# A change to a kernel

A Trainium2 kernel in Tile for eight cores. Each change is traced through the code before it is run; then its result is given, and at the end why.

## The inputs

From the reference program:

~~~python
D_MODEL = 1024
BATCH = 1
SEQ = 512
DEPTH = 1
ATTN_HEADS = 8
HEAD_DIM = 64
ATTN_WIDTH = ATTN_HEADS * HEAD_DIM
IDX_HEADS = 8
IDX_DIM = 64
TOPK_MAX = 256
Q_BLOCK = 128
POOL_WINDOWS = (2, 4, 8, 16)
POOL_GROUPS = len(POOL_WINDOWS)
POOL_WIDTH = D_MODEL - ATTN_WIDTH
POOL_GROUP_DIM = POOL_WIDTH // POOL_GROUPS
REL_BUCKETS = 32
REL_MAX_DIST = 128
N_GROUPS = 4
EXPERTS_PER_GROUP = 8
N_EXPERTS = N_GROUPS * EXPERTS_PER_GROUP
TOP_K_INNER = 2
D_EXPERT = 256
LN_EPS = 1e-5
DEEPNORM_ALPHA = (2 * DEPTH) ** 0.25
DEEPNORM_BETA = (8 * DEPTH) ** -0.25
Q_OFF = 0
K_OFF = Q_OFF + ATTN_WIDTH
V_OFF = K_OFF + ATTN_WIDTH
IQ_OFF = V_OFF + ATTN_WIDTH
IK_OFF = IQ_OFF + IDX_HEADS * IDX_DIM
IW_OFF = IK_OFF + IDX_DIM
P_OFF = IW_OFF + IDX_HEADS
IN_WIDTH = P_OFF + POOL_WIDTH
kernel_name = 'hybrid_dsa_pool_hmoe_deepnorm'
_drawn_inputs = setup_float32
def setup_float32(seed: int = 0) -> dict:
    key = jax.random.key(0)
    ks = jax.random.split(key, 17)
    nrm = lambda k, shape, s: jax.random.normal(k, shape, jnp.float32) * s
    col_scale = jnp.ones((IN_WIDTH,), jnp.float32).at[V_OFF:IQ_OFF].set(DEEPNORM_BETA)
    return {
        'x': nrm(ks[0], (BATCH, SEQ, D_MODEL), 1.0),
        'w_in': nrm(ks[1], (DEPTH, D_MODEL, IN_WIDTH), D_MODEL ** -0.5) * col_scale,
        'w_pool': nrm(ks[2], (DEPTH, POOL_GROUPS, POOL_GROUP_DIM, POOL_GROUP_DIM), POOL_GROUP_DIM ** -0.5),
        'pool_scale': 1.0 + nrm(ks[3], (DEPTH, POOL_WIDTH), 0.05),
        'w_out': nrm(ks[4], (DEPTH, D_MODEL, D_MODEL), D_MODEL ** -0.5) * DEEPNORM_BETA,
        'rel_bias': nrm(ks[5], (REL_BUCKETS, ATTN_HEADS), 0.5),
        'ln1_g': 1.0 + nrm(ks[6], (DEPTH, D_MODEL), 0.05),
        'ln1_b': nrm(ks[7], (DEPTH, D_MODEL), 0.02),
        'w_r1': nrm(ks[8], (DEPTH, D_MODEL, N_GROUPS), D_MODEL ** -0.5),
        'b_r1': nrm(ks[9], (DEPTH, N_GROUPS), 0.01),
        'w_r2': nrm(ks[10], (DEPTH, D_MODEL, N_EXPERTS), D_MODEL ** -0.5),
        'b_r2': nrm(ks[11], (DEPTH, N_EXPERTS), 0.01),
        'w_gate': nrm(ks[12], (DEPTH, N_EXPERTS, D_MODEL, D_EXPERT), D_MODEL ** -0.5),
        'w_up': nrm(ks[13], (DEPTH, N_EXPERTS, D_MODEL, D_EXPERT), D_MODEL ** -0.5),
        'w_down': nrm(ks[14], (DEPTH, N_EXPERTS, D_EXPERT, D_MODEL), D_EXPERT ** -0.5) * DEEPNORM_BETA,
        'ln2_g': 1.0 + nrm(ks[15], (DEPTH, D_MODEL), 0.05),
        'ln2_b': nrm(ks[16], (DEPTH, D_MODEL), 0.02),
    }
def setup_float32(seed=0):
    import zlib
    import numpy as np
    out = dict(_drawn_inputs(seed))
    spreads = {}
    factors = {'pool_scale': 3.225, 'rel_bias': 2.778, 'b_r1': 29.891, 'b_r2': 8.0, 'ln2_b': 2.861}
    for name, (base, spread) in spreads.items():
        noise = np.random.default_rng([zlib.crc32(name.encode()), seed]).standard_normal(out[name].shape)
        drawn = base * np.exp(spread * noise) if base else spread * noise
        out[name] = __import__('jax').numpy.asarray(drawn.astype(out[name].dtype))
    for name, factor in factors.items():
        out[name] = (out[name] * factor).astype(out[name].dtype)
    return out
def setup_inputs():
    return {k: jnp.asarray(v).astype(jnp.bfloat16) for k, v in setup_float32(0).items()}
~~~

## The kernel

This version passes the check below. Parts that the changes do not touch are left out, as marked.

~~~python
import math
from statistics import NormalDist
import ml_dtypes
import numpy as np
import concourse.bass as bass
from concourse import mybir
F = mybir.ActivationFunctionType
A = mybir.AluOpType
X = mybir.AxisListType.X
BF = mybir.dt.bfloat16
F32 = mybir.dt.float32
U32 = mybir.dt.uint32
I32 = mybir.dt.int32
ENG = mybir.EngineType
NEG = -1.0e30
LOW = -(2.0 ** 127)
ALPHA = 2.0 ** 0.25
EPS = 1e-5
GROUP = [list(range(8))]
CAP = 64
NIT = 4
def input_shard_spec():
    c = ("core_a", "core_b", "hbm")
    return {
        "x": (None, c, None),
        "w_gate": (None, c, None, None),
        "w_up": (None, c, None, None),
        "w_down": (None, c, None, None),
    }
def _rel_bucket(n):
    n = np.maximum(n, 0)
    nf = np.maximum(n, 1).astype(np.float32)
    large = 16 + (np.log(nf / np.float32(16)) / np.float32(math.log(8.0)) * np.float32(16)).astype(np.int32)
    large = np.minimum(large, 31)
    return np.where(n < 16, n, large)
def _consts():
# ... lines 37 to 45 left out
    iota = np.tile(np.arange(64, dtype=np.float32), (128, 1))
    strict -= 4096.0 * ident
    quad = np.tile(np.eye(32, dtype=np.float32), (4, 4)) / 1024.0
    cbf = np.concatenate([jrev, strict, quad], axis=1).astype(bf)
    thr = np.tile(np.arange(1, 9, dtype=np.float32) * CAP, (128, 1))
# ... lines 51 to 57 left out
    band = np.zeros((8, 128, 3, 128), np.float32)
# ... lines 59 to 86 left out
def kernel(tc, ins, outs):
    nc = tc.nc
    PE, V, S, G = nc.tensor, nc.vector, nc.scalar, nc.gpsimd
    id_np, cbf_np, cf_np, oh_np, band_np, caus_np, row_np = _consts()
    id_d = nc.inline_tensor(id_np, name="id_const")
    cbf_d = nc.inline_tensor(cbf_np, name="cbf_const")
    cf_d = nc.inline_tensor(cf_np, name="cf_const")
    oh_d = nc.inline_tensor(oh_np, name="oh_const")
    band_d = nc.inline_tensor(band_np, name="band_const")
    caus_d = nc.inline_tensor(caus_np, name="caus_const")
    row_d = nc.inline_tensor(row_np, name="row_const")
    tab_d = nc.dram_tensor("tab_scratch", [8, 1024], BF)
# ... lines 99 to 103 left out
        engines={ENG.PE, ENG.Activation, ENG.DVE, ENG.SP}
    ):
        def sb(name, shape, dt=BF, tag=None):
            return sp.tile(shape, dt, name=name, tag=tag or name)
        def ps(shape, dt=F32, tag="b"):
            return pp.tile(shape, dt, name="bank", tag=tag, bufs={"b": 3, "L": 4, "w": 1}[tag])
        wz = sb("wz", [128, 512])
        V.memset(wz[:], 0.0)
        p_warm = ps([128, 512], tag="w")
        def warm(n, w=256):
            for _ in range(n * 512 // w):
                PE.matmul(p_warm[:, 0:w], lhsT=wz[:, 0:128], rhs=wz[:, 0:w], start=True, stop=True)
# ... lines 116 to 122 left out
        cbf = sb("cbf", [128, 384])
# ... lines 124 to 131 left out
        band = sb("band", [128, 3, 128])
        bias = sb("bias", [128, 4, 512])
        w_o = sb("w_o", [128, 8, 1024])
        xr = sb("xr", [128, 512])
        wpl = sb("wpl", [64, 8, 128])
        pscale = sb("pscale", [128, 4])
# ... lines 138 to 144 left out
        def load(o, i, depth=3):
            d = nc.sync.dma_start(out=o, in_=i, allow_slow_non_contiguous=True)
            if len(loads) >= depth:
                tc.add_manual_dep(
                    d.ins, loads[-depth].ins.name,
                    mybir.DependencyInfo(mybir.DependencyClass.Sync, mybir.DependencyReason.DATA),
                    reason="bounded queue depth",
                )
            loads.append(d)
            return d
        V.memset(rbx[:], NEG)
        nc.sync.dma_start(out=xin[:], in_=xs_in[:, :])
        S.dma_start(out=idd[:], in_=id_d[:, :])
# ... lines 158 to 160 left out
        S.dma_start(out=ohc[:], in_=oh_d[:, :])
        S.dma_start(out=rbx[0:32, :], in_=ins["rel_bias"][:, :])
        S.preload_act_table(F.Exp)
        pid = nc.sync.partition_id()
# ... lines 165 to 182 left out
        onec = sb("onec", [128, 1], F32)
# ... lines 184 to 186 left out
        nhalf = sb("nhalf", [128, 1], F32)
# ... lines 188 to 219 left out
        ) as cc:
# ... lines 221 to 229 left out
            def iq_half(h):
                p_iq = ps([128, 2, 64], tag="L")
                for j in (2 * h, 2 * h + 1):
                    for k in range(8):
                        PE.matmul(p_iq[:, j - 2 * h, :], lhsT=w_iq[:, k, j * 128:(j + 1) * 128], rhs=xd[:, k, 0, :], start=(k == 0), stop=(k == 7))
                jj = slice(2 * h, 2 * h + 2)
                S.activation(iqblk[0:64, jj, 0:64], p_iq[0:64], F.Copy)
                V.tensor_copy(iqblk[64:128, jj, 64:128], p_iq[64:128])
# ... lines 238 to 251 left out
            for j in range(4):
                p_d = ps([128, 512], tag="L")
                PE.matmul(p_d[:], lhsT=iqblk[:, j, :], rhs=ikA[:], start=True, stop=True)
                if j % 2:
                    V.tensor_scalar(relu[:, j, :], p_d[:], 0.0, None, op0=A.max)
                else:
                    S.activation(relu[:, j, :], p_d[:], F.Relu)
            tab = sb("tab", [8, 1024])
            for hf in range(2):
                p_t = ps([8, 512])
                PE.matmul(p_t[:], lhsT=rbx[:], rhs=ohc[:, hf * 512:(hf + 1) * 512], start=True, stop=True)
                S.activation(tab[:, hf * 512:(hf + 1) * 512], p_t[:], F.Copy)
            S.dma_start(out=tab_d[:, :], in_=tab[:])
            off = 448 - pid * 64
            def toep(head0, nh, step):
                base = tab_d[head0:head0 + 1, bass.ds(off, 512)]
                return bass.AP(tensor=base.tensor, offset=base.offset, ap=[[1, 64], [step * 1024, nh], [1, 512]])
            wo_k = [4, 5, 6, 7, 0, 1, 2, 3]
            def wo_load(n):
                for _ in range(n):
                    k = wo_k.pop(0)
                    load(w_o[:, k, :], wout[:, k, :])
            wo_load(2)
            for a in range(2):
                load(bias[a * 64:(a + 1) * 64, :, :], toep(a, 4, 2))
            nc.sync.dma_start(out=cbf[:], in_=cbf_d[:, :])
            nc.sync.dma_start(out=band[:].rearrange("p a b -> p (a b)"), in_=band_d[bass.ds(pid, 1), :, :].rearrange("o p f -> (o p) f"))
            nc.sync.dma_start(out=wpl[:], in_=ins["w_pool"][0].rearrange("g (a c) d -> c (g a) d", a=2))
            nc.sync.dma_start(out=pscale[:], in_=ins["pool_scale"][0].rearrange("(g d) -> d g", d=128), allow_slow_non_contiguous=True)
            p_s = ps([128, 512])
            for j in range(4):
                PE.matmul(p_s[:], lhsT=wdiag[:, j, :], rhs=relu[:, j, :], start=(j == 0), stop=False, skip_group_check=True)
            st6 = sb("st6", [128, 6], F32)
            mv = sb("mv", [128, 2], F32)
            sig = sb("sig", [128, 1], F32)
            t = sb("t", [128, 1], F32)
            dn = sb("dn", [128, NIT], F32)
            V.bn_stats(st6[:], p_s[:])
            V.bn_aggr(mv[:], st6[:])
            G.tensor_tensor(sig[:], mv[:, 1:2], halfc[:], op=A.pow)
            G.tensor_scalar(pairm[:], dup, 1.0 / 1024.0, None, op0=A.mult)
            V.scalar_tensor_tensor(t[:], mv[:, 0:1], row[:, 0:1], row[:, 2:3], op0=A.mult, op1=A.add)
            cc.wait_inc(s_x, i2, acquire=[xA[:]])
            tok4 = (pidP % 2) * 256
            PE.matmul(p_s[:], lhsT=ident, rhs=caus[:], start=False, stop=True, skip_group_check=True)
            xb = sb("xb", [128, 512])
            S.activation(xb[:], p_s[:], F.Copy)
            p_k = ps([128, 256], tag="L")
            for k in range(8):
                PE.matmul(p_k[:], lhsT=wk[:, k, :], rhs=xA[:, k, bass.ds(tok4, 256)], start=(k == 0), stop=(k == 7))
            S.activation(ks[:], p_k[:], F.Copy)
            i3 = cc.remote_dma_broadcast_einops(kA[:], ks[:], remote_sem=s_k, repeat="R p f -> S p R f")
            p_q = ps([64, 512], tag="L")
            for k in range(8):
                PE.matmul(p_q[:], lhsT=wq[:, k, :], rhs=xA[:, k, :], start=(k == 0), stop=(k == 7))
            S.activation(qs[:], p_q[:], F.Copy, scale=0.125)
            i3q = cc.remote_dma_broadcast_einops(qA[:], qs[:], remote_sem=s_q, rearrange="R p (S f) -> S p R f")
            p_vu = ps([128, 4, 128])
            for tt in range(4):
                for k in range(8):
                    PE.matmul(p_vu[:, tt, :], lhsT=xA[:, k, tt * 128:(tt + 1) * 128], rhs=wvu[:, k, :, :].rearrange("p a f -> p (a f)"), start=(k == 0), stop=(k == 7))
            vs_done = S.activation(vs[:], p_vu[:, :, 0:64], F.Copy)
            S.activation(us[:], p_vu[:, :, 64:128], F.Copy)
            warm(3)
            i4 = cc.remote_dma_broadcast_einops(vA[:], vs[:].rearrange("p t f -> p (t f)"), remote_sem=s_v, repeat="R p f -> S p R f")
            def gated(d, gate):
                tc.add_manual_dep(
                    d.ins, gate.ins.name,
                    mybir.DependencyInfo(mybir.DependencyClass.Sync, mybir.DependencyReason.DATA),
                    reason="exchange first",
                )
            def gated_wo(n, gate):
                n0 = len(loads)
                wo_load(n)
                gated(loads[n0], gate)
            gated_wo(1, vs_done)
            junk = sb("junk", [128, 512])
            cnt = sb("cnt", [128, NIT + 1], F32)
            tm = sb("tm", [128, 1], F32)
            V.scalar_tensor_tensor(t[:], sig[:], row[:, 1:2], t[:], op0=A.mult, op1=A.add)
            V.tensor_scalar(dn[:], row[:, 4:4 + NIT], sig[:], None, op0=A.mult)
            for n in range(NIT):
                c = cnt[:, n:n + 1]
                V.tensor_scalar(junk[:], xb[:], t[:], 0.0, op0=A.is_ge, op1=A.add, accum_out=c)
                V.scalar_tensor_tensor(tm[:], dn[:, n:n + 1], -121.0, t[:], op0=A.mult, op1=A.add)
                V.scalar_tensor_tensor(t[:], c, dn[:, n:n + 1], tm[:], op0=A.mult, op1=A.add)
            ind = sb("ind", [128, 512], F32)
            m = sb("m", [128, 1], F32)
# ... lines 340 to 344 left out
            mb = sb("mb", [128, 512])
            bad = sb("bad", [128, 2], F32)
            V.tensor_scalar(ind[:], p_s[:], t[:], 0.0, op0=A.is_ge, op1=A.add, accum_out=c)
            V.scalar_tensor_tensor(y[:], ind[:], LOW, p_s[:], op0=A.mult, op1=A.add)
            V.tensor_tensor(m[:], row[:, 3:4], c, op=A.subtract)
            V.max(v8[:, 0:8], y[:])
            V.tensor_scalar(pen[:], row[:, 10:26], m[:], LOW, op0=A.is_ge, op1=A.mult)
            V.tensor_scalar(bad[:, 0:1], m[:], 16.5, None, op0=A.is_gt)
            V.scalar_tensor_tensor(v8b[:, 0:8], v8[:, 0:8], LOW / 2, pen[:, 0:8], op0=A.max, op1=A.add)
            V.scalar_tensor_tensor(bad[:, 1:2], m[:], -0.5, bad[:, 0:1], op0=A.is_lt, op1=A.add)
            V.match_replace(ind[:], v8b[:, 0:8], y[:], LOW)
            V.max(v8[:, 8:16], ind[:])
            V.scalar_tensor_tensor(v8b[:, 8:16], v8[:, 8:16], LOW / 2, pen[:, 8:16], op0=A.max, op1=A.add)
            V.match_replace(y[:], v8b[:, 8:16], ind[:], LOW)
            V.tensor_scalar(mb[:], y[:], -1.0e38, NEG, op0=A.is_gt, op1=A.mult)
            p_pl = ps([64, 4, 128])
            for o in range(4):
                PE.matmul(p_pl[:, o, :], lhsT=us[:, o, :], rhs=band[:, 0 if o == 0 else 1, :], start=True, stop=(o == 0))
                if o:
                    PE.matmul(p_pl[:, o, :], lhsT=us[:, o - 1, :], rhs=band[:, 2, :], start=False, stop=True)
            pls_done = S.activation(pls[:], p_pl[:].rearrange("p a b -> p (a b)"), F.Copy)
            p_fl = ps([1, 1])
            PE.matmul(p_fl[:], lhsT=bad[:, 1:2], rhs=onec[:], start=True, stop=True)
            fl = sb("fl", [1, 1], I32)
            S.activation(fl[:], p_fl[:], F.Copy)
            i5 = cc.remote_dma_broadcast_einops(plA[:], pls[:], remote_sem=s_pl, rearrange="R p (S f) -> S p R f")
            def small(o, i):
                nc.sync.dma_start(out=o, in_=i, allow_slow_non_contiguous=True)
            def spread(j, n):
                base = ins[n][0:1, :]
                if j < 2:
                    small(gb[:, j, :], bass.AP(tensor=base.tensor, offset=base.offset, ap=[[512, 2], [0, 64], [1, 512]]))
                else:
                    small(gq[:, j - 2, :], bass.AP(tensor=base.tensor, offset=base.offset, ap=[[256, 4], [0, 32], [1, 256]]))
            gated_wo(1, pls_done)
            small(cf[:], cf_d[:, :])
            small(br[:, 0:4], ins["b_r1"][:, :])
            small(br[:, 8:40], ins["b_r2"][:, :])
            wo_load(1)
            small(xr[0:64, :], xs_in[:, 0:512])
            wo_load(1)
            small(xr[64:128, :], xs_in[:, 512:1024])
            wo_load(1)
            spread(0, "ln1_g")
            wo_load(1)
            spread(1, "ln1_b")
            moe_loads = []
            for e in range(4):
                for m, n in ((0, "w_gate"), (1, "w_up")):
                    src = ins[n][0][e].rearrange("(k p) n -> p k n", p=128)
                    for h in range(2):
                        moe_loads.append((wgu[:, e, m, 4 * h:4 * h + 4], src[:, 4 * h:4 * h + 4]))
            for h in range(2):
                for e in range(4):
                    src = ins["w_down"][0][e].rearrange("(k p) n -> p k n", p=128)
                    moe_loads.append((wd[:, e, :, h * 512:(h + 1) * 512], src[:, :, h * 512:(h + 1) * 512]))
            def moe_load(n, gate=None):
                for _ in range(n):
                    d = load(*moe_loads.pop(0), depth=4)
                    if gate is not None:
                        gated(d, gate)
            moe_load(1)
            small(wr[:, :, 0:4], ins["w_r1"][0].rearrange("(k p) n -> p k n", p=128))
            moe_load(1)
            small(wr[:, :, 8:40], ins["w_r2"][0].rearrange("(k p) n -> p k n", p=128))
            moe_load(1)
            spread(2, "ln2_g")
            moe_load(1)
            spread(3, "ln2_b")
            moe_load(4)
            p_l = [ps([128, 512], tag="L") for _ in range(4)]
            for j in range(4):
                PE.matmul(p_l[j][:], lhsT=jrev, rhs=bias[:, j, :], start=True, stop=False, skip_group_check=True)
            cc.wait_inc(s_k, i3, acquire=[kA[:]])
            cc.wait_inc(s_q, i3q, acquire=[qA[:]])
            for a in range(2):
                pr = slice(a * 64, a * 64 + 64)
                S.activation(qblk[pr, :, a * 64:a * 64 + 64], qA[:].rearrange("p (j a) f -> p a j f", a=2)[:, a], F.Copy)
            for j in range(4):
                PE.matmul(p_l[j][:], lhsT=qblk[:, j, :], rhs=kA[:, 2 * j:2 * j + 2, :].rearrange("p t f -> p (t f)"), start=False, stop=True, skip_group_check=True)
            cc.wait_inc(s_v, i4, acquire=[vA[:]])
            cc.wait_inc(s_pl, i5, acquire=[plA[:]])
        catT = sb("catT", [128, 8, 64])
        fv = nc.values_load(fl[0:1, 0:1], engines=(ENG.DVE,), min_val=0, max_val=128)
        with tc.If(fv > 0):
            m8 = sb("m8", [128, 8], F32)
            V.tensor_copy(y[:], p_s[:])
            with tc.tile_critical(name="topk"):
                with V.Fori(0, 16):
                    V.max(m8[:], y[:])
                    V.match_replace(y[:], m8[:], y[:], LOW)
            V.tensor_scalar(mb[:], y[:], -1.0e38, NEG, op0=A.is_gt, op1=A.mult)
        lg = sb("lg", [128, 4, 512], F32)
        P = sb("P", [128, 4, 512])
# ... lines 439 to 442 left out
        PT = sb("PT", [128, 4, 4, 128])
        def soft1(j):
            V.tensor_tensor_reduce(lg[:, j, :], p_l[j][:], mb[:], -1.0, 3.0e38, A.add, A.min, nmax[:, j:j + 1])
            S.activation(P[:, j, :], lg[:, j, :], F.Exp, scale=-1.0, bias=nmax[:, j:j + 1], accum_out=den[:, j:j + 1])
        def soft2(j):
            V.reciprocal(rden[:, j:j + 1], den[:, j:j + 1])
            V.tensor_scalar(dg[:, j, :], ident, rden[:, j:j + 1], None, op0=A.mult)
        def trans(j):
            p_t = ps([128, 4, 128], tag="L")
            for tt in range(4):
                PE.matmul(p_t[:, tt, :], lhsT=P[:, j, tt * 128:(tt + 1) * 128], rhs=dg[:, j, :], start=True, stop=True)
            return p_t
        def evac(j, p_t, dve):
            if dve:
                V.tensor_copy(PT[:, j], p_t[:])
            else:
                S.activation(PT[:, j], p_t[:], F.Copy)
        def pv(j):
            p_av = ps([128, 64])
            for a in range(2):
                h = 2 * j + a
                for tt in range(4):
                    PE.matmul(p_av[a * 64:a * 64 + 64, :], lhsT=vA[:, h, tt * 64:(tt + 1) * 64], rhs=PT[:, j, tt, a * 64:a * 64 + 64], start=(tt == 0), stop=(tt == 3), skip_group_check=True)
            return p_av
        def cat(j, p_av):
            V.tensor_copy(catT[:, j, :], p_av[:])
        def oproj(j):
            for hf in range(2):
                PE.matmul(p_o[hf * 64:hf * 64 + 64, :], lhsT=catT[:, j, :], rhs=w_o[:, j, hf * 512:(hf + 1) * 512], start=False, stop=(j == 3), skip_group_check=True)
        soft1(0)
        soft1(1)
        warm(3)
        p_m = ps([128, 4, 64])
        pscf = sb("pscf", [128, 4], F32)
        S.activation(pscf[:], pscale[:], F.Copy)
        for g in range(4):
            for a in range(2):
                PE.matmul(p_m[:, g, :], lhsT=wpl[:, 2 * g + a, :], rhs=plA[:, 2 * g + a, :], start=(a == 0), stop=(a == 1))
        for g in range(4):
            S.activation(catT[:, 4 + g, :], p_m[:, g, :], F.Copy, scale=pscf[:, g:g + 1])
        soft1(2)
        soft2(0)
        warm(3)
        p0 = trans(0)
        warm(1)
        soft1(3)
        soft2(1)
        evac(0, p0, True)
        p1 = trans(1)
        p_o = ps([128, 512])
        for n, k in enumerate((4, 5, 6, 7)):
            for hf in range(2):
                PE.matmul(p_o[hf * 64:hf * 64 + 64, :], lhsT=catT[:, k, :], rhs=w_o[:, k, hf * 512:(hf + 1) * 512], start=(n == 0), stop=False, skip_group_check=True)
        a0 = pv(0)
        soft2(2)
        cat(0, a0)
        evac(1, p1, True)
        p2 = trans(2)
        oproj(0)
        warm(1)
        a1 = pv(1)
        evac(2, p2, False)
        soft2(3)
        cat(1, a1)
        p3 = trans(3)
        oproj(1)
        warm(1)
        a2 = pv(2)
        evac(3, p3, False)
        cat(2, a2)
        oproj(2)
        warm(1)
        a3 = pv(3)
        cat(3, a3)
        oproj(3)
        def ln_a(res, parts, w, mat, nm, wn=0):
            yy = sb("yy" + nm, [128, w], F32)
            sq = sb("sq" + nm, [128, w])
            n = len(parts)
            st = sb("st" + nm, [128, 2 * n], F32)
            p_st = ps([128, 2])
            warm(wn)
            PE.matmul(p_st[:], lhsT=onesf[:], rhs=epsr[:], start=True, stop=False)
            for h, p_y in enumerate(parts):
                hs = slice(h * w // n, (h + 1) * w // n)
                V.scalar_tensor_tensor(yy[:, hs], res[:, hs], ALPHA, p_y, op0=A.mult, op1=A.add, accum_out=st[:, 2 * h:2 * h + 1])
                S.activation(sq[:, hs], yy[:, hs], F.Square, accum_out=st[:, 2 * h + 1:2 * h + 2])
                PE.matmul(p_st[:], lhsT=mat, rhs=st[:, 2 * h:2 * h + 2], start=False, stop=(h == n - 1))
            return yy, p_st
        def ln_b(yy, p_st, w, g, nm):
            mv = sb("lmv" + nm, [128, 2], F32)
            nv = sb("nv" + nm, [128, 1], F32)
            rs = sb("rs" + nm, [128, 1], F32)
            u1 = sb("u1" + nm, [128, w], F32)
            V.tensor_copy(mv[:], p_st[:])
            V.scalar_tensor_tensor(nv[:], mv[:, 0:1], mv[:, 0:1], mv[:, 1:2], op0=A.mult, op1=A.subtract, reverse1=True)
            G.tensor_tensor(rs[:], nv[:], nhalf[:], op=A.pow)
            V.scalar_tensor_tensor(u1[:], yy[:], mv[:, 0:1], g, op0=A.subtract, op1=A.mult)
            return rs, u1
        def ln_c(rs, u1, b, o):
            return V.scalar_tensor_tensor(o, u1[:], rs[:], b, op0=A.mult, op1=A.add)
        hb = sb("hb", [128, 512])
        yy, p_st = ln_a(xr[:], [p_o[:, 0:256], p_o[:, 256:512]], 512, pairm[:], "1", 2)
        warm(7)
        rs, u1 = ln_b(yy, p_st, 512, gb[:, 0, :], "1")
        hb_done = ln_c(rs, u1, gb[:, 1, :], hb[:])
        moe_load(2, hb_done)
        hA = sb("hA", [128, 4, 1024])
        cA = sb("cA", [128, 4, 4])
        recv = sb("recv", [128, 2, 8, 256], tag="xA")
        oA = sb("oA", [128, 2, 8, 256], tag="w_iq")
        yp = sb("yp", [128, 4, 1024], tag="w_o")
        with tc.collective(replica_groups=GROUP, shared_outs=[hA[:], cA[:], recv[:], oA[:]], sems=7) as cc:
            s_h0, s_h1, s_c, s_y0, s_y1, s_o0, s_o1 = cc.sems
            s_y, s_o = (s_y0, s_y1), (s_o0, s_o1)
            j0 = cc.remote_dma_broadcast_einops(hA[:, :, 0:512], hb[0:64, :], remote_sem=s_h0, repeat="R (t i) f -> S (R i) t f", sizes=dict(t=4, i=16))
            j1 = cc.remote_dma_broadcast_einops(hA[:, :, 512:1024], hb[64:128, :], remote_sem=s_h1, repeat="R (t i) f -> S (R i) t f", sizes=dict(t=4, i=16))
            hT = sb("hT", [128, 2, 4, 64])
            p_h = ps([128, 4, 128], BF)
            for k in range(4):
                PE.transpose(p_h[:, k, :], hb[:, k * 128:(k + 1) * 128], ident)
            V.tensor_copy(hT[:].rearrange("p h c t -> p c h t"), p_h[:].rearrange("p c (h t) -> p c h t", h=2))
            p_r = ps([64, 40])
            PE.matmul(p_r[:], lhsT=ones[0:1, 0:64], rhs=br[:], start=True, stop=False)
            for k in range(8):
                PE.matmul(p_r[:], lhsT=hT[:, k // 4, k % 4, :], rhs=wr[:, k, :], start=False, stop=(k == 7))
            warm(10)
            gm = sb("gm", [64, 8], F32)
            gi = sb("gi", [64, 8], U32)
            V.max_with_indices(gm[:], gi[:], p_r[:, 0:8])
            gif = sb("gif", [64, 1], F32)
            V.tensor_copy(gif[:], gi[:, 0:1])
            gpen = sb("gpen", [64, 4], F32)
            V.tensor_scalar(gpen[:], row[0:64, 10:14], gif[:], NEG, op0=A.not_equal, op1=A.mult)
            lsel = sb("lsel", [64, 32], F32)
            V.tensor_tensor(lsel[:].rearrange("p (g e) -> p g e", g=4), p_r[:, 8:40].rearrange("p (g e) -> p g e", g=4), gpen[:].unsqueeze(2).to_broadcast([64, 4, 8]), op=A.add)
            em = sb("em", [64, 8], F32)
            V.max(em[:], lsel[:])
            nem = sb("nem", [64, 1], F32)
            V.tensor_scalar(nem[:], em[:, 0:1], -1.0, None, op0=A.mult)
            V.tensor_copy(top2[:, 0:2], em[:, 0:2])
            ngm = sb("ngm", [64, 1], F32)
            V.tensor_scalar(ngm[:], gm[:, 0:1], -1.0, None, op0=A.mult)
            E = sb("E", [64, 32], F32)
            S.activation(E[:], lsel[:], F.Exp, bias=nem[:])
            eg = sb("eg", [64, 4], F32)
            seg = sb("seg", [64, 1], F32)
            S.activation(eg[:], p_r[:, 0:4], F.Exp, bias=ngm[:], accum_out=seg[:])
            S.preload_act_table(F.Silu)
            mrk = sb("mrk", [64, 32], F32)
# ... lines 593 to 602 left out
            j2 = cc.remote_dma_broadcast_einops(cA[:], cmb[:], remote_sem=s_c, rearrange="R (t i) (S e) -> S (R i) t e", sizes=dict(t=4, i=16, e=4))
            cc.wait_inc(s_h0, j0, acquire=[hA[:, :, 0:512]])
            cc.wait_inc(s_h1, j1, acquire=[hA[:, :, 512:1024]])
            cc.wait_inc(s_c, j2, acquire=[cA[:]])
            msk = sb("msk", [128, 4, 4])
# ... lines 608 to 617 left out
            nxf = sb("nxf", [1, 1], F32)
            nxi = sb("nxi", [1, 1], I32)
            D = sb("D", [128, 4, 4, CAP])
            xg = sb("xg", [128, 8, 4 * CAP])
            wsl = sb("wsl", [128, 2], F32)
            DT = sb("DT", [128, 2, 4, 128])
            ys = sb("ys", [128, 2, 1024])
            sg = [sb("sg%d" % e, [128, 2, CAP], F32) for e in range(4)]
            aT = [sb("aT%d" % e, [128, 2, CAP]) for e in range(4)]
            yx = sb("yx", [128, 4, 1024], tag="lg")
            for tt in range(4):
                V.tensor_tensor(D[:, tt], iota.unsqueeze(1).to_broadcast([128, 4, CAP]), p_c[:, tt, :].unsqueeze(2).to_broadcast([128, 4, CAP]), op=A.is_equal)
            V.tensor_reduce(mx[:], p_c[0:1, 4, :], axis=X, op=A.max)
            V.tensor_scalar(nj[:], thr[0:1, :], mx[:], 0.0, op0=A.is_lt, op1=A.add, accum_out=nxf[:])
            V.tensor_scalar(nxf[:], nxf[:], 4.0, None, op0=A.mult)
            V.tensor_copy(nxi[:], nxf[:])
            V.tensor_copy(posf[:], p_c[:, 0:4, :])
            def gather(kk, act):
                p_g = ps([128, 2, 4 * CAP], tag="L")
                for b in range(2):
                    k = kk * 2 + b
                    for tt in range(4):
                        PE.matmul(p_g[:, b, :], lhsT=hA[:, tt, k * 128:(k + 1) * 128], rhs=D[:, tt].rearrange("p e c -> p (e c)"), start=(tt == 0), stop=(tt == 3))
                if act:
                    S.activation(xg[:, kk * 2:kk * 2 + 2, :], p_g[:], F.Copy)
                else:
                    V.tensor_copy(xg[:, kk * 2:kk * 2 + 2, :], p_g[:])
            gather(0, True)
            gather(1, True)
            nx = nc.values_load(nxi[0:1, 0:1], engines=(ENG.PE, ENG.Activation, ENG.DVE, ENG.Pool, ENG.SP), min_val=0, max_val=32)
            D2 = sb("D2", [128, 4, CAP])
            Dw = sb("Dw", [128, 4, CAP])
            xr2 = sb("xr2", [CAP, 1024], tag="plA")
            xg2 = sb("xg2", [128, 8, CAP], tag="kA")
            DT2 = sb("DT2", [CAP, 4, 128], tag="P")
            ys2 = sb("ys2", [CAP, 1024], tag="relu")
            sg2 = sb("sg2", [CAP, 256], F32)
            ar2 = sb("ar2", [CAP, 256])
            aT2 = sb("aT2", [128, 2, CAP])
            with tc.If(nx > 0):
                V.memset(yx[:], 0.0)
                with tc.For_i(0, nx) as i:
                    e = i % 4
                    pe = posf[:, :, bass.ds(e, 1)]
                    V.tensor_scalar(pe, pe, -float(CAP), None, op0=A.add)
                    V.tensor_tensor(D2[:], iota.unsqueeze(1).to_broadcast([128, 4, CAP]), pe.to_broadcast([128, 4, CAP]), op=A.is_equal)
                    V.tensor_tensor(Dw[:], D2[:], cA[:, :, bass.ds(e, 1)].to_broadcast([128, 4, CAP]), op=A.mult)
                    for hf in range(2):
                        p_g = ps([CAP, 512], tag="L")
                        for tt in range(4):
                            PE.matmul(p_g[:], lhsT=D2[:, tt, :], rhs=hA[:, tt, hf * 512:(hf + 1) * 512], start=(tt == 0), stop=(tt == 3))
                        V.tensor_copy(xr2[:, hf * 512:(hf + 1) * 512], p_g[:])
# ... lines 670 to 673 left out
                    p_f = ps([CAP, 2, 256], tag="L")
# ... lines 675 to 687 left out
                    for hf in range(2):
# ... lines 689 to 693 left out
                        for tt in range(4):
                            p_y = ps([128, 512], tag="L")
                            PE.matmul(p_y[:], lhsT=DT2[:, tt, :], rhs=ys2[:, hs], start=True, stop=True)
                            V.tensor_tensor(yx[:, tt, hs], p_y[:], yx[:, tt, hs], op=A.add)
            def gate_up(e):
                p_f = ps([128, 2, 2, CAP], tag="L")
                for mm in range(2):
                    for f in range(2):
                        for k in range(8):
                            PE.matmul(p_f[:, mm, f, :], lhsT=wgu[:, e, mm, k, f * 128:(f + 1) * 128], rhs=xg[:, k, e * CAP:(e + 1) * CAP], start=(k == 0), stop=(k == 7))
                S.activation(sg[e][:], p_f[:, 0], F.Silu)
                V.tensor_tensor(aT[e][:], sg[e][:], p_f[:, 1], op=A.mult)
            def down():
                for hf in range(2):
                    for pr in range(2):
                        p_y = ps([128, 512])
                        for a in range(2):
                            e = pr * 2 + a
                            for f in range(2):
                                PE.matmul(p_y[a * 64:a * 64 + 64, :], lhsT=aT[e][:, f, :], rhs=wd[:, e, f, hf * 512:(hf + 1) * 512], start=(f == 0), stop=(f == 1), skip_group_check=True)
                        if pr:
                            V.tensor_scalar(ys[:, pr, hf * 512:(hf + 1) * 512], p_y[:], wsl[:, pr:pr + 1], None, op0=A.mult)
                        else:
                            S.activation(ys[:, pr, hf * 512:(hf + 1) * 512], p_y[:], F.Copy, scale=wsl[:, pr:pr + 1])
            def combine(tts):
                for hf in range(2):
                    for tt in tts:
                        p_y = ps([128, 512], tag="L")
                        for pr in range(2):
                            PE.matmul(p_y[:], lhsT=DT[:, pr, tt, :], rhs=ys[:, pr, hf * 512:(hf + 1) * 512], start=(pr == 0), stop=(pr == 1))
                        o = yp[:, tt, hf * 512:(hf + 1) * 512]
                        if tt % 2:
                            V.tensor_copy(o, p_y[:])
                        else:
                            S.activation(o, p_y[:], F.Copy)
            gather(2, False)
            gather(3, True)
            gate_up(0)
            gate_up(1)
            p_w = ps([128, 2, 4])
            for pr in range(2):
                for tt in range(4):
                    PE.matmul(p_w[:, pr, :], lhsT=D[:, tt, 2 * pr:2 * pr + 2, :].rearrange("p e c -> p (e c)"), rhs=cA[:, tt, :], start=(tt == 0), stop=(tt == 3))
            for pr in range(2):
                for a in range(2):
                    S.activation(wsl[a * 64:a * 64 + 64, pr:pr + 1], p_w[a * 64:a * 64 + 64, pr, 2 * pr + a:2 * pr + a + 1], F.Copy)
            gate_up(2)
            for pr in range(2):
                p_t = ps([128, 4, 128], BF)
                for tt in range(4):
                    PE.transpose(p_t[:, tt, :], D[:, tt, 2 * pr:2 * pr + 2, :].rearrange("p e c -> p (e c)"), ident)
                V.tensor_copy(DT[:, pr], p_t[:])
            gate_up(3)
            down()
            incs = [[], []]
            for half in range(2):
                tp = slice(2 * half, 2 * half + 2)
                combine((2 * half, 2 * half + 1))
                with tc.If(nx > 0):
                    V.tensor_tensor(yp[:, tp], yp[:, tp], yx[:, tp], op=A.add)
                for cq in range(4):
                    incs[half].append(cc.remote_dma_broadcast_einops(
                        recv[cq * 32:cq * 32 + 32, half], yp[:, tp, cq * 256:cq * 256 + 256], remote_sem=s_y[half],
                        rearrange="R (S i) t f -> S (t i) R f", sizes=dict(t=2, i=16)))
                cc.wait_inc(s_y[half], sum(incs[half]), acquire=[recv[:, half]])
            ob = sb("ob", [128, 2, 256])
            hbq = sb("hbq", [128, 2, 256])
            S.activation(quadm[:], cbf[:, 256:384], F.Copy)
            for half in range(2):
                p_q = ps([128, 256])
                for cq in range(4):
                    h0 = (cq // 2) * 64 + half * 32
                    PE.matmul(p_q[cq * 32:cq * 32 + 32, :], lhsT=ident[:, h0:h0 + 32], rhs=hb[:, (cq % 2) * 256:(cq % 2) * 256 + 256], start=True, stop=True, skip_group_check=True, tile_position=(0, cq * 32))
                S.activation(hbq[:, half], p_q[:], F.Copy)
            warm(3)
            lna = []
            lnb = []
# ... lines 771 to 777 left out
            def send_o(half):
                ln_c(*lnb[half], gq[:, 1, :], ob[:, half])
                jo = cc.remote_dma_broadcast_einops(oA[:, half], ob[:, half], remote_sem=s_o[half], repeat="R p f -> S p R f")
                cc.wait_inc(s_o[half], jo, acquire=[oA[:, half]])
# ... lines 782 to 789 left out
~~~

## The check

Each version is built for the chip and then run in the instruction-level simulator with its race detector on. The run must end, and the outputs must be finite and agree with the reference within bounds. A version can fail by a data race, a semaphore race, a deadlock, NaN or inf, wrong values, a read of memory that it has not written, or a refusal by the build. The simulator fills memory that was never written with NaN and refuses most reads of bytes that still belong to an earlier tile. Tile gives a tile its slot at its first write; tiles of one tag take their slots in the order in which the code first writes them, while other ready work may be reordered; a deadlock over slots is found when the kernel is built.

## Change 1, to the kernel above

~~~diff
--- before.py
+++ after.py
@@ -271,13 +271,13 @@
                 for _ in range(n):
                     k = wo_k.pop(0)
                     load(w_o[:, k, :], wout[:, k, :])
-            wo_load(2)
+            wo_load(1)
             for a in range(2):
                 load(bias[a * 64:(a + 1) * 64, :, :], toep(a, 4, 2))
-            nc.sync.dma_start(out=cbf[:], in_=cbf_d[:, :])
             nc.sync.dma_start(out=band[:].rearrange("p a b -> p (a b)"), in_=band_d[bass.ds(pid, 1), :, :].rearrange("o p f -> (o p) f"))
             nc.sync.dma_start(out=wpl[:], in_=ins["w_pool"][0].rearrange("g (a c) d -> c (g a) d", a=2))
             nc.sync.dma_start(out=pscale[:], in_=ins["pool_scale"][0].rearrange("(g d) -> d g", d=128), allow_slow_non_contiguous=True)
+            nc.sync.dma_start(out=cbf[:], in_=cbf_d[:, :])
             p_s = ps([128, 512])
             for j in range(4):
                 PE.matmul(p_s[:], lhsT=wdiag[:, j, :], rhs=relu[:, j, :], start=(j == 0), stop=False, skip_group_check=True)
@@ -324,7 +324,6 @@
                 n0 = len(loads)
                 wo_load(n)
                 gated(loads[n0], gate)
-            gated_wo(1, vs_done)
             junk = sb("junk", [128, 512])
             cnt = sb("cnt", [128, NIT + 1], F32)
             tm = sb("tm", [128, 1], F32)
@@ -352,10 +351,15 @@
             V.tensor_scalar(bad[:, 0:1], m[:], 16.5, None, op0=A.is_gt)
             V.scalar_tensor_tensor(v8b[:, 0:8], v8[:, 0:8], LOW / 2, pen[:, 0:8], op0=A.max, op1=A.add)
             V.scalar_tensor_tensor(bad[:, 1:2], m[:], -0.5, bad[:, 0:1], op0=A.is_lt, op1=A.add)
+            p_fl = ps([1, 1])
+            PE.matmul(p_fl[:], lhsT=bad[:, 1:2], rhs=onec[:], start=True, stop=True)
+            fl = sb("fl", [1, 1], I32)
+            S.activation(fl[:], p_fl[:], F.Copy)
             V.match_replace(ind[:], v8b[:, 0:8], y[:], LOW)
             V.max(v8[:, 8:16], ind[:])
             V.scalar_tensor_tensor(v8b[:, 8:16], v8[:, 8:16], LOW / 2, pen[:, 8:16], op0=A.max, op1=A.add)
             V.match_replace(y[:], v8b[:, 8:16], ind[:], LOW)
+            fv = nc.values_load(fl[0:1, 0:1], engines=(ENG.DVE,), min_val=0, max_val=128)
             V.tensor_scalar(mb[:], y[:], -1.0e38, NEG, op0=A.is_gt, op1=A.mult)
             p_pl = ps([64, 4, 128])
             for o in range(4):
@@ -363,10 +367,6 @@
                 if o:
                     PE.matmul(p_pl[:, o, :], lhsT=us[:, o - 1, :], rhs=band[:, 2, :], start=False, stop=True)
             pls_done = S.activation(pls[:], p_pl[:].rearrange("p a b -> p (a b)"), F.Copy)
-            p_fl = ps([1, 1])
-            PE.matmul(p_fl[:], lhsT=bad[:, 1:2], rhs=onec[:], start=True, stop=True)
-            fl = sb("fl", [1, 1], I32)
-            S.activation(fl[:], p_fl[:], F.Copy)
             i5 = cc.remote_dma_broadcast_einops(plA[:], pls[:], remote_sem=s_pl, rearrange="R p (S f) -> S p R f")
             def small(o, i):
                 nc.sync.dma_start(out=o, in_=i, allow_slow_non_contiguous=True)
@@ -376,7 +376,7 @@
                     small(gb[:, j, :], bass.AP(tensor=base.tensor, offset=base.offset, ap=[[512, 2], [0, 64], [1, 512]]))
                 else:
                     small(gq[:, j - 2, :], bass.AP(tensor=base.tensor, offset=base.offset, ap=[[256, 4], [0, 32], [1, 256]]))
-            gated_wo(1, pls_done)
+            gated_wo(3, pls_done)
             small(cf[:], cf_d[:, :])
             small(br[:, 0:4], ins["b_r1"][:, :])
             small(br[:, 8:40], ins["b_r2"][:, :])
@@ -425,7 +425,6 @@
             cc.wait_inc(s_v, i4, acquire=[vA[:]])
             cc.wait_inc(s_pl, i5, acquire=[plA[:]])
         catT = sb("catT", [128, 8, 64])
-        fv = nc.values_load(fl[0:1, 0:1], engines=(ENG.DVE,), min_val=0, max_val=128)
         with tc.If(fv > 0):
             m8 = sb("m8", [128, 8], F32)
             V.tensor_copy(y[:], p_s[:])
@@ -469,9 +468,7 @@
         def oproj(j):
             for hf in range(2):
                 PE.matmul(p_o[hf * 64:hf * 64 + 64, :], lhsT=catT[:, j, :], rhs=w_o[:, j, hf * 512:(hf + 1) * 512], start=False, stop=(j == 3), skip_group_check=True)
-        soft1(0)
-        soft1(1)
-        warm(3)
+        warm(2)
         p_m = ps([128, 4, 64])
         pscf = sb("pscf", [128, 4], F32)
         S.activation(pscf[:], pscale[:], F.Copy)
@@ -480,40 +477,38 @@
                 PE.matmul(p_m[:, g, :], lhsT=wpl[:, 2 * g + a, :], rhs=plA[:, 2 * g + a, :], start=(a == 0), stop=(a == 1))
         for g in range(4):
             S.activation(catT[:, 4 + g, :], p_m[:, g, :], F.Copy, scale=pscf[:, g:g + 1])
-        soft1(2)
-        soft2(0)
-        warm(3)
-        p0 = trans(0)
-        warm(1)
-        soft1(3)
-        soft2(1)
-        evac(0, p0, True)
-        p1 = trans(1)
         p_o = ps([128, 512])
         for n, k in enumerate((4, 5, 6, 7)):
             for hf in range(2):
                 PE.matmul(p_o[hf * 64:hf * 64 + 64, :], lhsT=catT[:, k, :], rhs=w_o[:, k, hf * 512:(hf + 1) * 512], start=(n == 0), stop=False, skip_group_check=True)
+        soft1(0)
+        soft1(1)
+        soft1(2)
+        soft2(0)
+        t0 = trans(0)
+        soft1(3)
+        soft2(1)
+        t1 = trans(1)
+        evac(0, t0, True)
+        evac(1, t1, False)
         a0 = pv(0)
         soft2(2)
+        t2 = trans(2)
+        soft2(3)
+        t3 = trans(3)
         cat(0, a0)
-        evac(1, p1, True)
-        p2 = trans(2)
+        evac(2, t2, True)
+        evac(3, t3, False)
+        S.preload_act_table(F.Sqrt)
+        a1 = pv(1)
+        cat(1, a1)
         oproj(0)
-        warm(1)
-        a1 = pv(1)
-        evac(2, p2, False)
-        soft2(3)
-        cat(1, a1)
-        p3 = trans(3)
+        a2 = pv(2)
+        cat(2, a2)
         oproj(1)
-        warm(1)
-        a2 = pv(2)
-        evac(3, p3, False)
-        cat(2, a2)
-        oproj(2)
-        warm(1)
         a3 = pv(3)
         cat(3, a3)
+        oproj(2)
         oproj(3)
         def ln_a(res, parts, w, mat, nm, wn=0):
             yy = sb("yy" + nm, [128, w], F32)
@@ -531,22 +526,24 @@
             return yy, p_st
         def ln_b(yy, p_st, w, g, nm):
             mv = sb("lmv" + nm, [128, 2], F32)
-            nv = sb("nv" + nm, [128, 1], F32)
-            rs = sb("rs" + nm, [128, 1], F32)
+            ssq = sb("ssq" + nm, [128, 1], F32)
+            sd = sb("sd" + nm, [128, 1], F32)
             u1 = sb("u1" + nm, [128, w], F32)
             V.tensor_copy(mv[:], p_st[:])
-            V.scalar_tensor_tensor(nv[:], mv[:, 0:1], mv[:, 0:1], mv[:, 1:2], op0=A.mult, op1=A.subtract, reverse1=True)
-            G.tensor_tensor(rs[:], nv[:], nhalf[:], op=A.pow)
+            S.activation(ssq[:], p_st[:, 0:1], F.Square)
+            S.activation(sd[:], ssq[:], F.Sqrt, scale=-1.0, bias=mv[:, 1:2])
             V.scalar_tensor_tensor(u1[:], yy[:], mv[:, 0:1], g, op0=A.subtract, op1=A.mult)
-            return rs, u1
-        def ln_c(rs, u1, b, o):
-            return V.scalar_tensor_tensor(o, u1[:], rs[:], b, op0=A.mult, op1=A.add)
+            return sd, u1
+        def ln_c(sd, u1, b, o):
+            V.reciprocal(sd[:], sd[:])
+            return V.scalar_tensor_tensor(o, u1[:], sd[:], b, op0=A.mult, op1=A.add)
         hb = sb("hb", [128, 512])
         yy, p_st = ln_a(xr[:], [p_o[:, 0:256], p_o[:, 256:512]], 512, pairm[:], "1", 2)
         warm(7)
         rs, u1 = ln_b(yy, p_st, 512, gb[:, 0, :], "1")
+        S.preload_act_table(F.Exp)
         hb_done = ln_c(rs, u1, gb[:, 1, :], hb[:])
-        moe_load(2, hb_done)
+        moe_load(1, hb_done)
         hA = sb("hA", [128, 4, 1024])
         cA = sb("cA", [128, 4, 4])
         recv = sb("recv", [128, 2, 8, 256], tag="xA")
@@ -566,7 +563,7 @@
             PE.matmul(p_r[:], lhsT=ones[0:1, 0:64], rhs=br[:], start=True, stop=False)
             for k in range(8):
                 PE.matmul(p_r[:], lhsT=hT[:, k // 4, k % 4, :], rhs=wr[:, k, :], start=False, stop=(k == 7))
-            warm(10)
+            warm(14)
             gm = sb("gm", [64, 8], F32)
             gi = sb("gi", [64, 8], U32)
             V.max_with_indices(gm[:], gi[:], p_r[:, 0:8])
@@ -632,18 +629,19 @@
             V.tensor_scalar(nxf[:], nxf[:], 4.0, None, op0=A.mult)
             V.tensor_copy(nxi[:], nxf[:])
             V.tensor_copy(posf[:], p_c[:, 0:4, :])
-            def gather(kk, act):
-                p_g = ps([128, 2, 4 * CAP], tag="L")
-                for b in range(2):
-                    k = kk * 2 + b
-                    for tt in range(4):
-                        PE.matmul(p_g[:, b, :], lhsT=hA[:, tt, k * 128:(k + 1) * 128], rhs=D[:, tt].rearrange("p e c -> p (e c)"), start=(tt == 0), stop=(tt == 3))
-                if act:
-                    S.activation(xg[:, kk * 2:kk * 2 + 2, :], p_g[:], F.Copy)
-                else:
-                    V.tensor_copy(xg[:, kk * 2:kk * 2 + 2, :], p_g[:])
-            gather(0, True)
-            gather(1, True)
+            def gather(kks, acts):
+                p_gs = [ps([128, 2, 4 * CAP], tag="L") for _ in kks]
+                for tt in range(4):
+                    for kk, p_g in zip(kks, p_gs):
+                        for b in range(2):
+                            k = kk * 2 + b
+                            PE.matmul(p_g[:, b, :], lhsT=hA[:, tt, k * 128:(k + 1) * 128], rhs=D[:, tt].rearrange("p e c -> p (e c)"), start=(tt == 0 and b == 0), stop=(tt == 3), skip_group_check=True)
+                for kk, p_g, act in zip(kks, p_gs, acts):
+                    if act:
+                        S.activation(xg[:, kk * 2:kk * 2 + 2, :], p_g[:], F.Copy)
+                    else:
+                        V.tensor_copy(xg[:, kk * 2:kk * 2 + 2, :], p_g[:])
+            gather((0, 1), (True, True))
             nx = nc.values_load(nxi[0:1, 0:1], engines=(ENG.PE, ENG.Activation, ENG.DVE, ENG.Pool, ENG.SP), min_val=0, max_val=32)
             D2 = sb("D2", [128, 4, CAP])
             Dw = sb("Dw", [128, 4, CAP])
@@ -726,10 +724,7 @@
                             V.tensor_copy(o, p_y[:])
                         else:
                             S.activation(o, p_y[:], F.Copy)
-            gather(2, False)
-            gather(3, True)
-            gate_up(0)
-            gate_up(1)
+            gather((2, 3), (False, True))
             p_w = ps([128, 2, 4])
             for pr in range(2):
                 for tt in range(4):
@@ -737,13 +732,13 @@
             for pr in range(2):
                 for a in range(2):
                     S.activation(wsl[a * 64:a * 64 + 64, pr:pr + 1], p_w[a * 64:a * 64 + 64, pr, 2 * pr + a:2 * pr + a + 1], F.Copy)
-            gate_up(2)
             for pr in range(2):
                 p_t = ps([128, 4, 128], BF)
                 for tt in range(4):
                     PE.transpose(p_t[:, tt, :], D[:, tt, 2 * pr:2 * pr + 2, :].rearrange("p e c -> p (e c)"), ident)
                 V.tensor_copy(DT[:, pr], p_t[:])
-            gate_up(3)
+            for e in range(4):
+                gate_up(e)
             down()
             incs = [[], []]
             for half in range(2):
@@ -758,6 +753,7 @@
                 cc.wait_inc(s_y[half], sum(incs[half]), acquire=[recv[:, half]])
             ob = sb("ob", [128, 2, 256])
             hbq = sb("hbq", [128, 2, 256])
+            S.preload_act_table(F.Sqrt)
             S.activation(quadm[:], cbf[:, 256:384], F.Copy)
             for half in range(2):
                 p_q = ps([128, 256])
~~~

### Trace

1. The diff, hunk by hunk.
 - `wo_load(2)` becomes `wo_load(1)`; the `cbf` load moves after `pscale`.
 - `gated_wo(1, vs_done)` goes.
 - `p_fl` (tag "b"), `fl` and `fv` move up into the top-k code.
 - `gated_wo(1, pls_done)` becomes 3.
 - The old `fv` line goes.
 - The attention tail is reordered: `p_m`, `p_o`, then `soft1`, `trans` (tag "L"), `evac`, `pv` (tag "b"); a Sqrt preload is added.
 - `ln_b` and `ln_c` use Square, Sqrt and reciprocal with tiles `ssq`, `sd`; an Exp preload is added; `moe_load(2, hb_done)` becomes 1.
 - `warm(10)` becomes 14.
 - `gather` takes two "L" tiles at once and gives `start` only at `tt == 0 and b == 0`.
 - `gate_up` moves after the `DT` transposes; a Sqrt preload is added before `quadm`.

2. Does `w_o` still get all eight slices? `wo_k` has eight entries. The old counts are 2+1+1+1+1+1+1 = 8. The new counts are 1+3+1+1+1+1 = 8. Order 4,5,6,7,0,1,2,3 is popped unchanged, so every `w_o[:, k]` is written before `p_o` and `oproj` read it.

3. Can the queue of loads wait in a circle? Load i waits on load i-3. `gated_wo(3, pls_done)` gates only the first of its three. `pls_done` needs `us` and `band`; `band` is loaded earlier on the same queue. It needs no `w_o` slice. The gate therefore always opens.

4. Is `cbf` read before its new place? Between the old and new positions stand only the `band`, `wpl` and `pscale` loads. Its printed readers come later: `quadm` reads `cbf[:, 256:384]`, and `jrev` feeds `p_l`. The rest of the naming is in left-out lines; Tile tracks the write of `cbf[:]` in any case, and no compute line was passed over. Closed.

5. Early `p_fl`: are its operands ready, and is there a slot? `bad[:, 1:2]` is written by the line just above; `onec` comes from the start. Tag "b" has 3 slots: `p_s` holds one, `p_vu` one, `p_fl` the third. `p_pl` comes fourth and takes the slot of `p_vu` after `vs` and `us`, or that of `p_fl` after `fl`. No release waits on `p_pl`.

6. Can DVE hang at `fv`? `nc.values_load(fl...)` on DVE waits for ACT to write `fl`, which waits for the PE product, which waits for `bad`, issued earlier on DVE. ACT work ahead of `fl` in the code is `us` and older, none needing `mb` or a later DVE result. No cycle exists. The range 0 to 128 is as before, since `bad` has 128 rows of 0 or 1. The register is loaded once and read at `tc.If(fv > 0)`. The If still rewrites `mb` before any `soft1`.

7. "L" slots in the attention tail: `p_l[0..3]` fill all four. `trans(0)` needs `p_l[0]`, released by `soft1(0)`, which precedes it. `trans(1)` needs one of the slots released by `soft1(1)` or `soft1(2)`, both ahead. `trans(2)` and `trans(3)` follow `soft1(3)`, so all `p_l` tiles are already done; they need no evacuation of an earlier transpose. Each `soft2(j)` precedes `trans(j)`, so `dg[:, j]` exists.

8. "b" slots there: `p_m`, `p_o`, then `a0`. `p_s` ends with the If; `p_m` ends at the four scaled copies into `catT`. Take `p_m`=A, `p_o`=B, `a0`=C: `a1` takes A, `a2` takes C after `cat(0)`, `a3` takes A after `cat(1)`, `p_st` takes C after `cat(2)`. Each `cat` stands before the next request, and no slot is asked of an unfinished `p_o`.

9. `p_o` accumulation: `start=(n == 0)` occurs once per `hf`, on partitions 0-63 and 64-127. The Trainium skill (PSUM) confines the clearing to the quadrants written, so the halves do not erase each other. Then `oproj` 0 to 3 add; each reads `catT[:, j]` after `cat(j)`. `oproj(2)` after `cat(3)` is harmless. `evac(3)` precedes `pv(3)`.

10. New norm arithmetic. `p_st` gives the mean in column 0 and the mean square plus epsilon in column 1, as the old use of `mv` implies. Old: (mv1 - mv0²)^(-0.5). New: `ssq` = mv0², `sd` = sqrt(-ssq + mv1), then the reciprocal. These agree. The bias `mv[:, 1:2]` is fp32 [128,1] in SBUF, written by `V.tensor_copy(mv[:], p_st[:])`. Is the argument positive? It is variance plus epsilon over residual rows of scale near one, so yes. ScalarE reading PSUM is legal.

11. Do that ACT read of `p_st` and the DVE copy of it collide? They touch one bank from two engines, which the PSUM page of the Trainium skill calls an error if simultaneous. Tile serialises same-bank accesses of two engines within a tensor, reads included, so they are ordered.

12. Is Sqrt accurate enough? The Trainium skill (ScalarE) warns of a loose 65536 ULP budget but measures at most 58 ULP in [1,2). Even the budget is about 0.4 to 0.8 percent, near bf16 rounding. Table choice: a pass loads the right set before each activation, so preload position costs time only. `V.reciprocal(sd[:], sd[:])` is in place with matching shapes, and each `ln_c` call takes its own `sd` slot, provided the suffixes in the left-out LN2 lines stay distinct.

13. `gather` bits. `p_g` is 2 × 256 fp32 = 2048 bytes, exactly one bank. Trip tt=0, kk=0: b=0 clears the bank and writes columns 0-255; b=1 without `start` finds clear bits and overwrites 256-511. The same happens for kk=1 in its own bank. At tt=1 and tt=2 both halves add; tt=3 finishes. Would `start` on both halves have been wrong? With tt outermost, the b=1 clear at tt=0 would clear b=0's bits, and b=0 would lose its first term at tt=1. The condition avoids precisely that. The order b=0 before b=1 is code order on one engine with the same operands ready.

14. "L" slots around it: two tiles per `gather`, four slots. After `gather((0, 1), ...)` both are evacuated by ACT. `gather((2, 3), ...)` asks for two, then four `gate_up` tiles follow, each freed by Silu and the multiply. `p_w` and two `p_t` on "b" are evacuated before `down`. `wsl`, `DT` and `aT` are all written before their readers in `down` and `combine`.

15. Are all expert weights loaded? `moe_loads` holds 4·2·2 + 2·4 = 24. Printed old calls give 1+1+1+1+4+2 = 10, new 9. The remaining calls are in left-out lines, so whether they drain the list or use a fixed count is not shown. A fixed 14 would leave `wd[:, 3, :, 512:1024]` unwritten; the print shows neither.

16. Space: `nv` and `rs` (4 bytes each) are replaced by `ssq` and `sd`, so no growth. `warm(14)` writes only `p_warm`.

17. Weighing: no printed line yields a fault. The riskiest new access is the b=1 accumulation in `gather`, closed by `start=(tt == 0 and b == 0)` on a one-bank tile. The remaining uncertainty is the unseen drain of `moe_loads`. The forecast is a pass.

Verdict before the run: it passes the check (chance of passing: 83 in 100).

### Result

The version passed the check.

## Why change 1 passed

A near version read memory that it had not written, or went out of bounds:

~~~text
concourse.bass_interp.WorkerFailure: Worker process crashed during simulation: 1 (exit code 1), 2 (exit code 1), 5 (exit code 1), 6 (exit code 1), 7 (exit code 1), 8 (exit code 1)
Worker 1 raised RuntimeError: Attempt to read data for sbuf tensor w_o_148 (id: 22) accessed memory that's uninitialized
(The other workers' errors are in this exception's `raised`, and on stderr.)
~~~

From that version to this one:

~~~diff
--- before.py
+++ after.py
@@ -273,10 +273,10 @@
                     load(w_o[:, k, :], wout[:, k, :])
             wo_load(1)
-            load(band[:].rearrange("p a b -> p (a b)"), band_d[bass.ds(pid, 1), :, :].rearrange("o p f -> (o p) f"))
-            load(wpl[:], ins["w_pool"][0].rearrange("g (a c) d -> c (g a) d", a=2))
-            load(pscale[:], ins["pool_scale"][0].rearrange("(g d) -> d g", d=128))
             for a in range(2):
                 load(bias[a * 64:(a + 1) * 64, :, :], toep(a, 4, 2))
-            load(cbf[:], cbf_d[:, :])
+            nc.sync.dma_start(out=band[:].rearrange("p a b -> p (a b)"), in_=band_d[bass.ds(pid, 1), :, :].rearrange("o p f -> (o p) f"))
+            nc.sync.dma_start(out=wpl[:], in_=ins["w_pool"][0].rearrange("g (a c) d -> c (g a) d", a=2))
+            nc.sync.dma_start(out=pscale[:], in_=ins["pool_scale"][0].rearrange("(g d) -> d g", d=128), allow_slow_non_contiguous=True)
+            nc.sync.dma_start(out=cbf[:], in_=cbf_d[:, :])
             p_s = ps([128, 512])
             for j in range(4):
@@ -377,5 +377,5 @@
                 else:
                     small(gq[:, j - 2, :], bass.AP(tensor=base.tensor, offset=base.offset, ap=[[256, 4], [0, 32], [1, 256]]))
-            gated_wo(2, pls_done)
+            gated_wo(3, pls_done)
             small(cf[:], cf_d[:, :])
             small(br[:, 0:4], ins["b_r1"][:, :])
@@ -488,5 +488,4 @@
         t0 = trans(0)
         soft1(3)
-        S.preload_act_table(F.Sqrt)
         soft2(1)
         t1 = trans(1)
@@ -501,4 +500,5 @@
         evac(2, t2, True)
         evac(3, t3, False)
+        S.preload_act_table(F.Sqrt)
         a1 = pv(1)
         cat(1, a1)
@@ -536,5 +536,6 @@
             return sd, u1
         def ln_c(sd, u1, b, o):
-            return V.scalar_tensor_tensor(o, u1[:], sd[:], b, op0=A.divide, op1=A.add)
+            V.reciprocal(sd[:], sd[:])
+            return V.scalar_tensor_tensor(o, u1[:], sd[:], b, op0=A.mult, op1=A.add)
         hb = sb("hb", [128, 512])
         yy, p_st = ln_a(xr[:], [p_o[:, 0:256], p_o[:, 256:512]], 512, pairm[:], "1", 2)
~~~

The place most easily broken is the feeding of `w_o`. Its eight slices are loaded by popping `wo_k = [4, 5, 6, 7, 0, 1, 2, 3]`, and the change moves loads between three calls: `wo_load(2)` becomes `wo_load(1)`, `gated_wo(1, vs_done)` goes, and `gated_wo(1, pls_done)` becomes `gated_wo(3, pls_done)`. Four single `wo_load(1)` calls follow. The kernel before the change loads 2+1+1+4 = 8, and this version 1+3+4 = 8.

The near version has `gated_wo(2, pls_done)`, so 1+2+4 = 7. The last entry, 3, is never popped, and `oproj(3)` still reads `w_o[:, 3, ...]`. Its message names `w_o_148` as uninitialized. It does not print the reading instruction; `oproj(3)` is likely, being the only printed reader of that slice. Of the lines that differ, only `gated_wo(2, pls_done)` changes how many slices are written.

The deciding rule comes from the check and the message: the simulator refuses most reads of bytes never written, here the read of `w_o`. Tile can order reads behind a write only where a write exists. What a chip would read from those bytes was not run.

The other delicate line is `start=(tt == 0 and b == 0)` in `gather`. With `tt` outermost, the PSUM page's whole-bank clearing makes a second `start` on the bank drop the first half's partial sum.

The trace in hindsight. The forecast was right. Step 2 decided it: its sum 1+3+1+1+1+1 = 8 matches the eight entries of `wo_k`, the very count that the near version misses by one.

One step has false words. Step 3 says "Load i waits on load i-3"; that holds for `load` at its default depth, but `moe_load` passes `depth=4`, so those loads wait on load i-4. No circle follows from either.

Step 15 rested on left-out lines. The result settles its doubt: 9 of the 24 expert loads are printed in calls, so the unseen lines issue the other 15, not a fixed 14. Step 10 took the contents of `p_st` from the old use of `mv`, and step 12 assumed suffixes in left-out lines; the pass agrees with both.

To carry over. When a change redistributes loads among calls that pop a shared list, add up the counts of every call against the length of the list, and check that the slice popped last is written before the line that reads it.
